# A change to a kernel

A Trainium2 kernel in raw Bass. Each change is traced through the code before it is run; then its result is given, and at the end why.

## The inputs

From the reference program:

~~~python
D_MODEL = 1024
BATCH = 1
SEQ = 2048
DEPTH = 1
CHUNK = 64
N_META = 16
PREFIX_LEN = 128
HEAD_DIM = 64
A_HEADS = 8
A_KV_HEADS = 2
A_GROUP = A_HEADS // A_KV_HEADS
WINDOW = 128
WINDOW_CHUNKS = WINDOW // CHUNK
B_HEADS = 8
Q_BLOCK = 128
D_MIX = (A_HEADS + B_HEADS) * HEAD_DIM
N_BUCKETS = 32
MAX_DISTANCE = 128
N_GROUPS = 4
EXPERTS_PER_GROUP = 8
N_EXPERTS = N_GROUPS * EXPERTS_PER_GROUP
TOP_K_IN_GROUP = 2
D_EXPERT = 512
MOE_BLOCK = 128
LN_EPS = 1e-5
DN_ALPHA = (2 * DEPTH) ** 0.25
DN_BETA = (8 * DEPTH) ** -0.25
N_IN = 2 * A_HEADS * 0 + A_HEADS * HEAD_DIM + 2 * A_KV_HEADS * HEAD_DIM + 3 * B_HEADS * HEAD_DIM + B_HEADS
kernel_name = "hybrid_swa_sink_fox_hmoe_block"
_drawn_inputs = setup_inputs
def setup_inputs(seed: int = 0) -> dict:
    key = jax.random.key(seed)
    ks = jax.random.split(key, 24)
    f32 = jnp.float32
    def nrm(k, shape, scale):
        return jax.random.normal(k, shape, f32) * scale
    return {
        'x': nrm(ks[0], (BATCH, SEQ, D_MODEL), 1.0),
        'meta': nrm(ks[1], (N_META, D_MODEL), 1.0),
        'ln_in_g': 1.0 + nrm(ks[2], (D_MODEL,), 0.02),
        'ln_in_b': nrm(ks[3], (D_MODEL,), 0.02),
        'rel_bias': nrm(ks[4], (N_BUCKETS, A_HEADS), 0.5),
        'w_in': nrm(ks[5], (DEPTH, D_MODEL, N_IN), D_MODEL ** -0.5),
        'b_f': jnp.linspace(1.0, 6.0, B_HEADS, dtype=f32)[None, :] + nrm(ks[6], (DEPTH, B_HEADS), 0.1),
        'sinks': nrm(ks[7], (DEPTH, A_HEADS), 0.5),
        'w_o': nrm(ks[8], (DEPTH, D_MIX, D_MODEL), D_MIX ** -0.5 * DN_BETA),
        'ln1_g': 1.0 + nrm(ks[9], (DEPTH, D_MODEL), 0.02),
        'ln1_b': nrm(ks[10], (DEPTH, D_MODEL), 0.02),
        'w_rg': nrm(ks[11], (DEPTH, D_MODEL, N_GROUPS), D_MODEL ** -0.5),
        'b_rg': nrm(ks[12], (DEPTH, N_GROUPS), 0.01),
        'w_re': nrm(ks[13], (DEPTH, D_MODEL, N_EXPERTS), D_MODEL ** -0.5),
        'b_re': nrm(ks[14], (DEPTH, N_EXPERTS), 0.01),
        'w_e_gate': nrm(ks[15], (DEPTH, N_EXPERTS, D_MODEL, D_EXPERT), D_MODEL ** -0.5),
        'w_e_up': nrm(ks[16], (DEPTH, N_EXPERTS, D_MODEL, D_EXPERT), D_MODEL ** -0.5),
        'w_e_down': nrm(ks[17], (DEPTH, N_EXPERTS, D_EXPERT, D_MODEL), D_EXPERT ** -0.5 * DN_BETA),
        'ln2_g': 1.0 + nrm(ks[18], (DEPTH, D_MODEL), 0.02),
        'ln2_b': nrm(ks[19], (DEPTH, D_MODEL), 0.02),
    }
def setup_inputs(seed=0):
    import zlib
    import numpy as np
    out = dict(_drawn_inputs(seed))
    spreads = {}
    factors = {'meta': 8.022,
     'sinks': 64.0,
     'b_rg': 7.108,
     'b_re': 19.711,
     'ln2_g': 8.469,
     'ln2_b': 8.271}
    for name, (base, spread) in spreads.items():
        noise = np.random.default_rng([zlib.crc32(name.encode()), seed]).standard_normal(out[name].shape)
        drawn = base * np.exp(spread * noise) if base else spread * noise
        out[name] = __import__('jax').numpy.asarray(drawn.astype(out[name].dtype))
    for name, factor in factors.items():
        out[name] = (out[name] * factor).astype(out[name].dtype)
    return out
~~~

## The kernel

This version passes the check below. Parts that the changes do not touch are left out, as marked.

~~~python
from contextlib import ExitStack
import concourse.bass as bass
from concourse import mybir
ALU = mybir.AluOpType
ACT = mybir.ActivationFunctionType
AX = mybir.AxisListType
F32 = mybir.dt.float32
F32R = mybir.dt.float32r
I32 = mybir.dt.int32
U32 = mybir.dt.uint32
P = 128
D = 1024
KT = D // P
SEQ = 2048
META = 16
TOK = SEQ + META
TILES = SEQ // P
HD = 64
A_HEADS = 8
A_KV = 2
# ... lines 21 to 29 left out
N_GROUPS = 4
PER_GROUP = 8
N_EXPERTS = N_GROUPS * PER_GROUP
D_EXPERT = 512
# ... lines 34 to 43 left out
def wait(engine, sem, value):
    if isinstance(value, int) and value <= 0:
        return
    engine.wait_ge(sem, value)
# ... lines 48 to 52 left out
    def sb(self, name, shape, dt=F32):
        return self.ctx.enter_context(self.nc.sbuf_tensor(f"{self.phase}_{name}", shape, dt))
    def ps(self, name, shape, dt=F32):
        return self.ctx.enter_context(self.nc.psum_tensor(f"{self.phase}_{name}", shape, dt))
    def sem(self, name):
        self.cleared.append(self.nc.alloc_semaphore(name=f"{self.phase}_{name}"))
        return self.cleared[-1]
# ... lines 60 to 65 left out
def row_broadcast(ap, parts):
    return bass.AP(ap.tensor, ap.offset, [[0, parts]] + [list(x) for x in ap.ap])
def phase_project(nc, sems, ident, t, gates):
    with ExitStack() as ctx:
        m = Space(nc, ctx, "proj", sems)
        gain = m.sb("gain", [P, D])
        shift = m.sb("shift", [P, D])
# ... lines 73 to 84 left out
        GW = GROUP_CHUNKS * P
        w_raw = m.sb("w_raw", [P, 2, KT, GW])
        w_hi = m.sb("w_hi", [P, 2, KT, GW], F32R)
        w_lo = m.sb("w_lo", [P, 2, KT, GW], F32R)
# ... lines 89 to 101 left out
        const_in = m.sem("const_in")
# ... lines 103 to 105 left out
        w_in = [m.sem(f"w_in{i}") for i in range(2)]
# ... lines 107 to 116 left out
        w_high = m.sem("w_high")
        w_split = m.sem("w_split")
# ... lines 119 to 167 left out
            def body(sb, first, last):
                for g in range(GROUPS):
                    if g + 1 < GROUPS:
                        load_w(sb, g + 1)
                    elif not last:
                        load_w(sb + 1, 0)
                    if g < 4 and not last:
                        load_x(tile_slot(sb + 1, g), x_rows(sb + 1, g), P)
# ... lines 176 to 227 left out
        def _(act):
# ... lines 229 to 236 left out
            def norm(tile, rows):
                n, slot, use = tile
                x, nm = xt[0:rows, slot], nmean[0:rows, slot:slot + 1]
                act.wait_ge(x_in[slot], 16 * (use + 1))
                wait(act, h_ready, n - 1)
                nc.scalar.activation(junk[0:rows], x, ACT.Copy, scale=-1.0 / D, accum_out=nm).then_inc(averaged, 1)
                act.wait_ge(averaged, n + 1)
                nc.scalar.activation(junk[0:rows], x, ACT.Square, bias=nm,
                                     accum_out=ssq[0:rows, slot:slot + 1]).then_inc(squared, 1)
                act.wait_ge(squared, n + 1)
                nc.scalar.activation(std[0:rows, slot:slot + 1], ssq[0:rows, slot:slot + 1], ACT.Sqrt,
                                     scale=1.0 / D, bias=eps[0:rows, :]).then_inc(rooted, 1)
# ... lines 249 to 303 left out
        def _(dve):
# ... lines 305 to 309 left out
            def norm(tile, rows):
                n, slot, use = tile
                dve.wait_ge(rooted, n + 1)
                nc.vector.reciprocal(rstd[0:rows, slot:slot + 1], std[0:rows, slot:slot + 1]).then_inc(scaled, 1)
                wait(dve, h_stored[slot], 16 * (use if slot else use - 1))
                wait(dve, transposed, n - 1)
                nc.vector.scalar_tensor_tensor(out=hrow[0:rows, slot], in0=xt[0:rows, slot],
                                               scalar=nmean[0:rows, slot:slot + 1], in1=gain[0:rows],
                                               op0=ALU.add, op1=ALU.mult).then_inc(normed, 1)
                dve.wait_ge(scaled, n + 1)
                dve.wait_ge(normed, n + 1)
                nc.vector.scalar_tensor_tensor(out=hrow[0:rows, slot], in0=hrow[0:rows, slot],
                                               scalar=rstd[0:rows, slot:slot + 1], in1=shift[0:rows],
                                               op0=ALU.mult, op1=ALU.add).then_inc(h_ready, 1)
# ... lines 324 to 368 left out
        def _(pe):
# ... lines 370 to 377 left out
            def products(out, whi, wlo, hhi, hlo):
                for k in range(KT):
                    nc.tensor.matmul(out, whi[:, k], hhi[:, k], start=k == 0, stop=False)
                    nc.tensor.matmul(out, whi[:, k], hlo[:, k], start=False, stop=False)
                    last = nc.tensor.matmul(out, wlo[:, k], hhi[:, k], start=False, stop=k == KT - 1)
                return last
# ... lines 384 to 387 left out
            def body(sb, first, last):
# ... lines 389 to 391 left out
                def turn_v(vi, c):
                    pe.wait_ge(chunk_out, CPS * sb + c + 1)
                    wait(pe, v_ready, 5 * sb + vi)
                    for j in range(4):
                        done = nc.tensor.transpose(ps_v[:, j * P:(j + 1) * P], vT[:, vi % 2, j * P:(j + 1) * P], ident[:])
                    done.then_inc(v_turned, 1)
                pe.wait_ge(hT_split, 1 + 4 * (sb + 1))
                for c in range(CPS):
# ... lines 400 to 408 left out
                    if first and (c in meta_chunks or c == CHUNKS):
                        i = meta_chunks.index(c) if c != CHUNKS else 10
                        done = products(ps_meta[:, i * META:(i + 1) * META], whi, wlo, mT_hi[:], mT_lo[:])
# ... lines 412 to 419 left out
                if first:
# ... lines 421 to 425 left out
                    for i in range(4):
                        done = nc.tensor.transpose(ps_v[0:META, i * P:(i + 1) * P],
# ... lines 428 to 447 left out
def phase_window(nc, sems, ident, t, gates):
    with ExitStack() as ctx:
        m = Space(nc, ctx, "win", sems)
        PREV = META + CHUNK
        SPAN = PREV + P
# ... lines 453 to 513 left out
        summed = m.sem("summed")
# ... lines 515 to 528 left out
        def is_tile(n, number):
            return isinstance(n, int) and n == number
        def before(n, slot, use):
            return n - 1, 1 - slot, use if slot else use - 1
        def after(n, slot, use):
            return n + 1, 1 - slot, use + 1 if slot else use
# ... lines 535 to 539 left out
        def _(sp):
# ... lines 541 to 554 left out
            def load(n, slot, use):
                if not is_tile(n, TILES - 1):
                    load_queries(*after(n, slot, use))
                wait(sp, pv_used, 2 * (n - 1))
                sp.dma_start(v_cur[:, slot], t["v"][bass.ds(META + n * P, P), 0:A_KV * HD]).then_inc(v_in[slot], 16)
                sp.dma_start(v_prev[0:META, slot], t["v"][0:META, 0:A_KV * HD]).then_inc(v_in[slot], 16)
                start = 0 if is_tile(n, 0) else n * P - CHUNK
                sp.dma_start(v_prev[META:PREV, slot],
                             t["v"][bass.ds(META + start, CHUNK), 0:A_KV * HD]).then_inc(v_in[slot], 16)
# ... lines 564 to 596 left out
        def _(act):
# ... lines 598 to 621 left out
            def copy_outputs(n, slot, use):
                for kv in range(A_KV):
                    act.wait_ge(pv_used, 2 * n + kv + 1)
                    wait(act, o_turned, 2 * n - 1 + kv)
                    nc.scalar.activation(oT[0:HD, kv], ps_o[kv][0:HD], ACT.Copy).then_inc(oT_out, 1)
# ... lines 627 to 649 left out
        def _(dve):
# ... lines 651 to 663 left out
            for kv in range(A_KV):
                dve.wait_ge(k_high, 2 * (kv + 1))
                for (src, dst), (_, high) in zip(windows(kv, k_lo), windows(kv, k_hi)):
                    nc.vector.tensor_tensor(dst, src, high.bitcast(F32), ALU.subtract).then_inc(k_split, 1)
            def queries_low(n, slot, use):
                dve.wait_ge(q_high, n + 1)
                nc.vector.tensor_tensor(q_two[HD:P, slot], q_raw[HD:P, slot], q_two[HD:P, slot].bitcast(F32),
                                        ALU.subtract).then_inc(q_split, 1)
            def add_bias(n, slot, use, half):
# ... lines 673 to 687 left out
                if half == 1:
                    wait(dve, sink_exp, n - 1)
                    nc.vector.tensor_tensor(gap[:, slot], sink[:], top[:, slot], ALU.subtract).then_inc(gapped, 1)
# ... lines 691 to 694 left out
            def sums(n, slot, use):
                dve.wait_ge(probs, A_HEADS * (n + 1))
                dve.wait_ge(sink_exp, n + 1)
                nc.vector.tensor_tensor(inv[:, slot], total[:, slot], esink[:, slot], ALU.add).then_inc(summed, 1)
                dve.wait_ge(summed, n + 1)
# ... lines 700 to 713 left out
            nc.vector.tensor_tensor(forget[:], fa[:], fm[:], ALU.subtract).then_inc(dstep, 1)
# ... lines 715 to 739 left out
        def _(pe):
# ... lines 741 to 744 left out
            def scores(n, slot, use):
                pe.wait_ge(q_split, n + 1)
                for h in range(A_HEADS):
# ... lines 748 to 752 left out
                    done = nc.tensor.matmul(out, q_two[:, slot, h], window_of(k_lo, kv, n), start=False, stop=True)
                    if h % 2:
                        done.then_inc(s_done, 1)
            def turn(n, slot, use, i):
# ... lines 757 to 760 left out
                for j, h in enumerate(heads):
                    out = ps_pT[:, i % 2, j * P:(j + 1) * P]
                    if i % 2 == 0:
                        done = nc.tensor.transpose(out[0:PREV], s[:, slot, h, 0:PREV], ident[:])
                    else:
                        done = nc.tensor.transpose(out, s[:, slot, h, PREV:SPAN], ident[:])
                done.then_inc(p_turned, 1)
            def values(n, slot, use, kv):
# ... lines 769 to 773 left out
                cols = slice(kv * HD, (kv + 1) * HD)
                nc.tensor.matmul(ps_o[kv][0:HD], v_prev[0:PREV, slot, cols], pT[0:PREV, 2 * kv], start=True, stop=False)
                nc.tensor.matmul(ps_o[kv][0:HD], v_cur[:, slot, cols], pT[:, 2 * kv + 1], start=False, stop=True
                                 ).then_inc(pv_used, 1)
            def turn_back(n, slot, use):
                for kv in range(A_KV):
                    pe.wait_ge(oT_out, 2 * n + kv + 1)
                    for j in range(4):
                        done = nc.tensor.transpose(ps_o[kv][:, j * P:(j + 1) * P], oT[:, kv, j * P:(j + 1) * P], ident[:])
                    done.then_inc(o_turned, 1)
# ... lines 784 to 790 left out
            def body(n, slot, use):
                scores(n, slot, use)
                if not is_tile(n, 0):
                    if not is_tile(n, 1):
                        turn_back(*before(*before(n, slot, use)))
                    attend(*before(n, slot, use))
                if is_tile(n, TILES - 1):
                    turn_back(*before(n, slot, use))
                    attend(n, slot, use)
                    turn_back(n, slot, use)
# ... lines 801 to 817 left out
def phase_forget(nc, sems, ident, t):
    with ExitStack() as ctx:
# ... lines 820 to 824 left out
        S_BANKS, T_BANKS = 3, 3
        P_SLOTS = 4
# ... lines 827 to 883 left out
        summed = m.sem("summed")
# ... lines 885 to 912 left out
        def _(sp):
            def body(pair, last):
                for u in range(2):
                    head = 2 * pair + u
                    row = u * HD + pair * P
                    cols = bass.ds(A_KV * HD + row, HD)
# ... lines 919 to 927 left out
                    if isinstance(pair, int) and head == 0:
                        sp.wait_ge(v_tail, 1)
                    sp.dma_start(v_raw[:, 0:TILES], t["v"][0:SEQ, cols].rearrange("(b p) d -> p b d", p=P)
                                 ).then_inc(v_in, 16)
                    sp.dma_start(v_raw[0:META, TILES], t["v"][SEQ:TOK, cols]).then_inc(v_in, 16)
                    wait(sp, biased, CHS * (pair - 1) + CHS // 2 * (u + 1) + 1)
                    sp.dma_start(ncum[:, u], row_broadcast(t["ncum"][bass.ds(head, 1), :].squeeze(0), P)
# ... lines 935 to 937 left out
        def _(pool):
# ... lines 939 to 943 left out
            def split_low(pair, u):
                head = 2 * pair + u
                pool.wait_ge(k_high, head + 1)
                nc.gpsimd.tensor_tensor(k_lo[:, u], k_raw[:], k_hi[:, u].bitcast(F32), ALU.subtract).then_inc(k_split, 1)
                pool.wait_ge(k_split, head + 1)
                pool.wait_ge(q_high, head + 1)
                nc.gpsimd.tensor_tensor(q_two[HD:P, u], q_raw[HD:P], q_two[HD:P, u].bitcast(F32),
                                        ALU.subtract).then_inc(q_split, 1)
                pool.wait_ge(q_split, head + 1)
                pool.wait_ge(v_high, head + 1)
                nc.gpsimd.tensor_tensor(v_lo[:, u], v_raw[:], v_hi[:, u].bitcast(F32), ALU.subtract).then_inc(v_split, 1)
# ... lines 955 to 958 left out
            def body(pair, last):
                split_low(pair, 1)
                store(pair, 0)
                if not last:
                    split_low(pair + 1, 0)
                store(pair, 1)
# ... lines 965 to 969 left out
        def _(act):
            def split_high(pair, u):
# ... lines 972 to 974 left out
                nc.scalar.activation(k_hi[:, u], k_raw[:], ACT.Copy).then_inc(k_high, 1)
                act.wait_ge(q_in, 32 * (head + 1))
                nc.scalar.activation(q_two[:, u], q_raw[:], ACT.Copy).then_inc(q_high, 1)
                act.wait_ge(v_in, 32 * (head + 1))
                wait(act, pv_group, GRS * (pair - 1) + GRS // 2 * (u + 1))
                nc.scalar.activation(v_hi[:, u], v_raw[:], ACT.Copy).then_inc(v_high, 1)
            def exponentials(pair, n, piece, first, width):
                slot = n % SLOTS
                if piece == 0:
                    act.wait_ge(maxed, TILES2 * pair + n + 1)
                    wait(act, summed, TILES2 * pair + n + 1 - 2 * SLOTS)
                done = nc.scalar.activation(s[:, slot, first:first + width], s[:, slot, first:first + width], ACT.Exp,
                                            bias=ntop[:, slot:slot + 1], accum_out=total[:, n % (2 * SLOTS), piece:piece + 1])
                done.then_inc(probs, 1)
            def probabilities_high(pair, number, blocks):
                act.wait_ge(p_turned, GRS * pair + number + 1)
                wait(act, pv_group, GRS * pair + number + 1 - P_SLOTS)
                cols = slice(0, len(blocks) * P)
                nc.scalar.activation(pT_hi[:, number % P_SLOTS, cols], ps_pT[number % T_BANKS][:, cols],
                                     ACT.Copy).then_inc(pT_high, 1)
            def copy_output(pair, number):
# ... lines 996 to 1000 left out
                nc.scalar.activation(oT[0:HD, n % 2], ps_o[n % 2][0:HD, 0:P], ACT.Copy).then_inc(oT_out, 1)
# ... lines 1002 to 1018 left out
            nc.scalar.activation(future_r[:], future[:], ACT.Copy).then_inc(masks_ready, 1)
            nc.scalar.activation(ident_r[:], ident[:], ACT.Copy).then_inc(masks_ready, 1)
# ... lines 1021 to 1023 left out
        def _(dve):
# ... lines 1025 to 1045 left out
            def probabilities_low(pair, number, blocks):
                dve.wait_ge(pT_high, GRS * pair + number + 1)
                slot, cols = number % P_SLOTS, slice(0, len(blocks) * P)
                nc.vector.tensor_tensor(pT_lo[:, slot, cols], ps_pT[number % T_BANKS][:, cols],
                                        pT_hi[:, slot, cols].bitcast(F32),
                                        ALU.subtract).then_inc(pT_split, 1)
            def outputs_of(pair, number):
# ... lines 1053 to 1058 left out
                nc.vector.tensor_reduce(inv[:, slot:slot + 1], total[:, n % (2 * SLOTS), 0:len(pieces(n))],
                                        AX.X, ALU.add).then_inc(summed, 1)
                dve.wait_ge(summed, TILES2 * pair + n + 1)
# ... lines 1062 to 1068 left out
            def body(pair, last):
                for _, work in steps():
                    for what, n, (number, *rest) in work:
                        if what == "scores":
                            add_bias(pair, n, number, *rest)
                        else:
                            probabilities_low(pair, number, *rest)
                            outputs_of(pair, number - BACK)
                for number in range(GRS, GRS + BACK):
                    outputs_of(pair, number - BACK)
# ... lines 1079 to 1083 left out
        def _(pe):
            def scores(pair, n, number, key, width):
# ... lines 1086 to 1095 left out
                done = nc.tensor.matmul(bank[:, 0:width], q, k_lo[:, u, key:key + width], start=False,
                                        stop=masked >= key + width)
                if masked < key + width:
                    done = nc.tensor.matmul(bank[:, masked - key:width], ident_r[:],
                                            future_r[:, masked - P * i:key + width - P * i], start=False, stop=True)
                done.then_inc(s_done, 1)
            def turn(pair, n, number, blocks):
# ... lines 1103 to 1105 left out
                for j, (_, key, width) in enumerate(blocks):
                    done = nc.tensor.transpose(ps_pT[number % T_BANKS][0:width, j * P:(j + 1) * P],
                                               s[:, n % SLOTS, key:key + width], ident[:])
                done.then_inc(p_turned, 1)
            def values(pair, number):
# ... lines 1111 to 1119 left out
                for j, (b, _, width) in enumerate(blocks):
# ... lines 1121 to 1125 left out
                    done = nc.tensor.matmul(out, v_lo[0:width, u, b], high, start=False, stop=b == i + 1)
                done.then_inc(pv_group, 1)
# ... lines 1128 to 1133 left out
            def body(pair, last):
                for _, work in steps():
                    for what, n, item in work:
                        if what == "scores":
                            scores(pair, n, *item)
                        else:
                            turn(pair, n, *item)
                            turn_back(pair, item[0] - BACK)
                            values(pair, item[0] - PRODUCTS)
                for number in range(GRS, GRS + BACK):
                    turn_back(pair, number - BACK)
                    values(pair, number - PRODUCTS)
            pe.wait_ge(zeroed, T_BANKS + 1)
            pe.wait_ge(masks_ready, 2)
            head_pairs(pe, body)
def phase_mix(nc, sems, ident, t, logits):
    with ExitStack() as ctx:
        m = Space(nc, ctx, "mix", sems)
# ... lines 1152 to 1158 stand in the diff
        b_router = m.sb("b_router", [P, NR])
        eps = m.sb("eps", [P, 1])
        o = m.sb("o", [P, 2, D])
        h = m.sb("h", [P, 2, D])
        oT_hi = m.sb("oT_hi", [P, 2, KT, P], F32R)
        oT_lo = m.sb("oT_lo", [P, 2, KT, P], F32R)
        r = m.sb("r", [P, 2, D])
        h1 = m.sb("h1", [P, 2, D])
        junk = m.sb("junk", [P, D])
        h1T = m.sb("h1T", [P, KT, P])
        nmean = m.sb("nmean", [P, 2])
        ssq = m.sb("ssq", [P, 2])
        std = m.sb("std", [P, 2])
        rstd = m.sb("rstd", [P, 2])
        ps_oT = m.ps("ps_oT", [P, KT, P])
# ... lines 1174 to 1182 stand in the diff
        h_in = [m.sem(f"h_in{i}") for i in range(2)]
        o_turned = m.sem("o_turned")
        oT_high = m.sem("oT_high")
        oT_split = m.sem("oT_split")
        mixed = m.sem("mixed")
        summed = m.sem("summed")
        averaged = m.sem("averaged")
        squared = m.sem("squared")
# ... lines 1191 to 1197 left out
        routed = m.sem("routed")
        logits_ready = m.sem("logits_ready")
        block = ctx.enter_context(nc.Block())
        def tiles(engine, body):
            body(0, 0, 0)
            body(1, 1, 0)
            with engine.Fori(1, TILES // 2 - 1) as pair:
                body(2 * pair, 0, pair)
# ... lines 1206 to 1233 stand in the diff
            nc.gpsimd.memset(eps[:], EPS).then_inc(eps_ready, 1)
            def store(n, slot, use):
                pool.wait_ge(h1_ready, n + 1)
                pool.dma_start(t["h1"][bass.ds(n * P, P), :], h1[:, slot]).then_inc(h1_stored[slot], 16)
            tiles(pool, store)
            for i in range(2):
# ... lines 1240 to 1248 stand in the diff
                nc.scalar.activation(oT_hi[:, slot], ps_oT[:], ACT.Copy).then_inc(oT_high, 1)
            def norm(n, slot, use):
                nm = nmean[:, slot:slot + 1]
                act.wait_ge(summed, n + 1)
                wait(act, h1_ready, n - 1)
                nc.scalar.activation(junk[:], r[:, slot], ACT.Copy, scale=-1.0 / D, accum_out=nm).then_inc(averaged, 1)
                act.wait_ge(averaged, n + 1)
                nc.scalar.activation(junk[:], r[:, slot], ACT.Square, bias=nm,
                                     accum_out=ssq[:, slot:slot + 1]).then_inc(squared, 1)
                act.wait_ge(squared, n + 1)
                nc.scalar.activation(std[:, slot:slot + 1], ssq[:, slot:slot + 1], ACT.Sqrt,
                                     scale=1.0 / D, bias=eps[:]).then_inc(rooted, 1)
            def copy_h1T(n, slot, use):
                act.wait_ge(h1_turned, n + 1)
                wait(act, routed, n)
# ... lines 1264 to 1283 stand in the diff
            def residual(n, slot, use):
                dve.wait_ge(h_in[slot], 16 * (use + 1))
                dve.wait_ge(mixed, n + 1)
                nc.vector.scalar_tensor_tensor(out=r[:, slot], in0=h[:, slot], scalar=ALPHA, in1=ps_mix[:],
                                               op0=ALU.mult, op1=ALU.add).then_inc(summed, 1)
            def norm(n, slot, use):
                dve.wait_ge(rooted, n + 1)
                nc.vector.reciprocal(rstd[:, slot:slot + 1], std[:, slot:slot + 1]).then_inc(scaled, 1)
                wait(dve, h1_stored[slot], 16 * use)
                wait(dve, h1_turned, n - 1)
                nc.vector.scalar_tensor_tensor(out=h1[:, slot], in0=r[:, slot], scalar=nmean[:, slot:slot + 1],
                                               in1=gain[:], op0=ALU.add, op1=ALU.mult).then_inc(normed, 1)
                dve.wait_ge(scaled, n + 1)
                dve.wait_ge(normed, n + 1)
                nc.vector.scalar_tensor_tensor(out=h1[:, slot], in0=h1[:, slot], scalar=rstd[:, slot:slot + 1],
                                               in1=shift[:], op0=ALU.mult, op1=ALU.add).then_inc(h1_ready, 1)
            def keep_logits(n, slot, use):
# ... lines 1301 to 1316 stand in the diff
        def _(pe):
            def turn_o(n, slot, use):
                pe.wait_ge(o_in[slot], 16 * (use + 1))
                wait(pe, oT_split, n)
# ... lines 1321 to 1357 stand in the diff
LEAST_PAIRS = 2 * SEQ // P // 2
def phase_route(nc, sems, ident, t, logits, route):
    with ExitStack() as ctx:
        m = Space(nc, ctx, "route", sems)
        T, G, E, X = TILES, N_GROUPS, PER_GROUP, N_EXPERTS
        left_g = m.sb("left_g", [P, G])
        left_x = m.sb("left_x", [P, X])
        before = m.sb("before", [P, P])
# ... lines 1366 to 1418 left out
        def _(pool):
# ... lines 1420 to 1435 left out
            constant(nc.gpsimd.affine_select(out=before[:], in_=ones[:], compare_op=ALU.is_gt, fill=0.0, base=0,
# ... lines 1437 to 1441 left out
            for i in range(2):
                pool.wait_ge(rows_ready, i + 1)
                for n in range(T):
                    pool.indirect_dma_start(out=t["row_token"], out_offset=bass.IndirectOffsetOnAxis(
                        ap=route["row"][i][:, n:n + 1], axis=0), in_=(token, second)[i][:, n:n + 1], in_offset=None
# ... lines 1447 to 1455 left out
        def _(dve):
# ... lines 1457 to 1473 left out
            v.tensor_tensor(gcand[:], gl, wide(gmax[:], G), ALU.subtract).then_inc(to_exp, 1)
# ... lines 1475 to 1477 left out
            then(v.tensor_scalar(hide[:], group[:], 1.0, -NEG, ALU.subtract, ALU.mult))
            for g in range(G):
                cols = slice(g * E, (g + 1) * E)
                v.tensor_tensor(el[:, :, cols], xl[:, :, cols], group[:, :, g:g + 1].to_broadcast([P, T, E]), ALU.mult)
            then(v.memset(first[:], 0.0))
            for g in range(G):
                cols = slice(g * E, (g + 1) * E)
                last = v.tensor_tensor(el[:, :, cols], el[:, :, cols], hide[:, :, g:g + 1].to_broadcast([P, T, E]), ALU.add)
# ... lines 1486 to 1496 left out
            v.tensor_tensor(den[:], top[1][:], top[0][:], ALU.subtract).then_inc(to_exp, 1)
# ... lines 1498 to 1500 left out
            then(v.tensor_tensor(route["gate"][0][:], den[:], gweight[:], ALU.mult))
            then(v.tensor_tensor(route["gate"][1][:], route["gate"][0][:], ratio[:], ALU.mult))
# ... lines 1503 to 1509 left out
            then(v.tensor_tensor(blocks[:], ends[:], blocks[:], ALU.subtract))
# ... lines 1511 to 1513 left out
            for i in range(2):
                then(v.tensor_tensor(cand[:], place[:], pick[i][:], ALU.mult))
                then(v.tensor_reduce(row_f[:], cand[:], AX.X, ALU.add))
                v.tensor_copy(route["row"][i][:], row_f[:]).then_inc(rows_ready, 1)
# ... lines 1518 to 1521 left out
            v.tensor_copy(route["expert"][:, 0:ROWS], expert_f[:])
            v.memset(route["expert"][:, ROWS:], 0)
            v.memset(route["fresh"][:, ROWS:], 0)
            v.memset(route["tokens"][:, ROWS:], float(NOBODY))
            v.memset(route["codes"][:, ROWS:], float(NOBODY))
            v.memset(route["fresh"][:, 0:1], 1)
            then(v.tensor_tensor(route["fresh"][:, 1:ROWS], expert_f[:, 1:ROWS], expert_f[:, 0:ROWS - 1], ALU.not_equal))
            then(v.tensor_scalar(pairs_i[:], ends[0:1, X - 1:X], float(1 - 2 * LEAST_PAIRS), None, ALU.add))
            then(v.tensor_scalar(route["more_pairs"][:], pairs_i[:], 1, None, ALU.arith_shift_right))
            dve.wait_ge(tok_turned, 1)
            codes = route["codes"][:, 0:ROWS]
            then(v.tensor_copy(codes, ps_tok[:, 0:ROWS]))
            then(v.tensor_scalar(route["tokens"][:, 0:ROWS], codes, float(SEQ), float(-SEQ), ALU.is_ge, ALU.mult))
            then(v.tensor_tensor(route["tokens"][:, 0:ROWS], route["tokens"][:, 0:ROWS], codes, ALU.add))
        @block.tensor
        def _(pe):
# ... lines 1538 to 1540 left out
            nc.tensor.matmul(ps_rank[:].rearrange("p t x -> p (t x)"), before[:], flat, start=True, stop=True)
# ... lines 1542 to 1545 left out
def phase_experts(nc, sems, ident, t, route):
    with ExitStack() as ctx:
        m = Space(nc, ctx, "moe", sems)
        DT = D_EXPERT // P
        RING = 4
        w_raw = m.sb("w_raw", [P, KT, 2, D_EXPERT])
        d_raw = m.sb("d_raw", [P, DT, D])
        w_hi = m.sb("w_hi", [P, RING, 2 * D_EXPERT], F32R)
        w_lo = m.sb("w_lo", [P, RING, 2 * D_EXPERT], F32R)
# ... lines 1555 to 1612 left out
        def block_pairs(engine, body):
            more = engine.value_load(route["more_pairs"][0:1, 0:1], min_val=0, max_val=ROWS // 2 - LEAST_PAIRS)
# ... lines 1615 to 1623 left out
        def is_block(b, number):
            return isinstance(b, int) and b == number
        def before(b, slot, use):
            return b - 1, 1 - slot, use if slot else use - 1
        def after(b, slot, use):
            return b + 1, 1 - slot, use + 1 if slot else use
        @block.sync
        def _(sp):
            def look_up(b):
                return (sp.value_load(route["expert"][0:1, bass.ds(b, 1)], min_val=0, max_val=N_EXPERTS - 1),
                        sp.value_load(route["fresh"][0:1, bass.ds(b, 1)], min_val=0, max_val=1))
            def fetch_gate_up(b):
                expert, fresh = look_up(b)
                for half in range(2):
                    ks = slice(half * KT // 2, (half + 1) * KT // 2)
                    wait(sp, *gu_count(b - 1, KT // 2 * (half + 1) - 1))
                    wait(sp, *gu_count(b - 1, GU_POOL[half]))
                    for j, name in enumerate(("w_e_gate", "w_e_up")):
                        src = t[name][0, bass.ds(expert, 1)].squeeze(0).rearrange("(k p) n -> p k n", p=P)
                        sp.dma_start(w_raw[:, ks, j], src[:, ks], cond=fresh).then_inc(gu_in[half], 16)
            def fetch_down(b):
# ... lines 1645 to 1647 left out
                for half in range(2):
                    ks = slice(half * DT // 2, (half + 1) * DT // 2)
# ... lines 1650 to 1652 left out
            def body(b, slot, use):
                fetch_gate_up(b + 1)
                fetch_down(b)
            block_pairs(sp, body)
        @block.gpsimd
        def _(pool):
# ... lines 1659 to 1672 left out
            def gu_low(b, k):
                pool.wait_ge(gu_high, KT * b + k + 1)
                nc.gpsimd.tensor_tensor(w_lo[:, k % RING], w_raw[:, k].rearrange("p j n -> p (j n)"),
                                        w_hi[:, k % RING].bitcast(F32), ALU.subtract).then_inc(gu_split_pool, GU_STEP)
            def dn_low(b, k):
                pool.wait_ge(dn_high, DT * b + k + 1)
                nc.gpsimd.tensor_tensor(d_lo[:, k], d_raw[:, k], d_hi[:, k].bitcast(F32),
                                        ALU.subtract).then_inc(dn_split_pool, DN_STEP)
# ... lines 1681 to 1687 left out
            def body(b, slot, use):
# ... lines 1689 to 1691 left out
                if not is_block(b, 0):
                    gather(*after(b, slot, use))
# ... lines 1694 to 1713 left out
        def _(act):
            def gu_highs(b, ks):
                for k in ks:
# ... lines 1717 to 1719 left out
                    nc.scalar.activation(w_hi[:, k % RING], w_raw[:, k].rearrange("p j n -> p (j n)"),
                                         ACT.Copy).then_inc(gu_high, 1)
            def dn_highs(b):
                for k in range(DT):
# ... lines 1724 to 1726 left out
                    nc.scalar.activation(d_hi[:, k], d_raw[:, k], ACT.Copy).then_inc(dn_high, 1)
            def x_high(b, slot):
                act.wait_ge(x_turned, b + 1)
                wait(act, gu_used, KT * (b - 1))
                nc.scalar.activation(xT_hi[:, slot], ps_x[:], ACT.Copy).then_inc(xT_high, 1)
# ... lines 1732 to 1735 left out
            def hidden_high(b):
                act.wait_ge(h_turned, b + 1)
                wait(act, dn_used, DT * b)
                nc.scalar.activation(hT_hi[:], ps_h[:], ACT.Copy).then_inc(hT_high, 1)
            def output(b, slot, use):
                act.wait_ge(dn_used, DT * (b + 1))
                wait(act, y_stored[slot], 16 * use)
                nc.scalar.activation(y[:, slot], ps_y[:], ACT.Copy).then_inc(y_copied, 1)
            x_high(0, 0)
            def body(b, slot, use):
                gu_highs(b, range(0, KT // 2))
                if not is_block(b, 0):
                    if not is_block(b, 1):
                        output(b - 2, slot, use - 1)
                    hidden_high(b - 1)
                gu_highs(b, range(KT // 2, KT))
                if not is_block(b, 0):
                    dn_highs(b - 1)
                swish(b)
                x_high(b + 1, 1 - slot)
# ... lines 1756 to 1761 left out
        def _(dve):
# ... lines 1763 to 1770 left out
            def gu_lows(b, ks):
                for k in ks:
                    if k in GU_DVE:
                        dve.wait_ge(gu_high, KT * b + k + 1)
                        nc.vector.tensor_tensor(w_lo[:, k % RING], w_raw[:, k].rearrange("p j n -> p (j n)"),
                                                w_hi[:, k % RING].bitcast(F32), ALU.subtract).then_inc(gu_split_dve, 1)
            def dn_lows(b):
                for k in DN_DVE:
                    dve.wait_ge(dn_high, DT * b + k + 1)
                    nc.vector.tensor_tensor(d_lo[:, k], d_raw[:, k], d_hi[:, k].bitcast(F32),
                                            ALU.subtract).then_inc(dn_split_dve, 1)
            def x_low(b, slot):
                dve.wait_ge(xT_high, b + 1)
                nc.vector.tensor_tensor(xT_lo[:, slot], ps_x[:], xT_hi[:, slot].bitcast(F32), ALU.subtract).then_inc(xT_split, 1)
# ... lines 1785 to 1790 left out
            def hidden_low(b):
                dve.wait_ge(hT_high, b + 1)
                nc.vector.tensor_tensor(hT_lo[:], ps_h[:], hT_hi[:].bitcast(F32), ALU.subtract).then_inc(hT_split, 1)
            def body(b, slot, use):
                if not is_block(b, 0):
                    pick_index(*after(b, slot, use))
                gu_lows(b, range(0, KT // 2))
                if not is_block(b, 0):
                    hidden_low(b - 1)
                gu_lows(b, range(KT // 2, KT))
                if not is_block(b, 0):
                    dn_lows(b - 1)
                    pick_code(*before(b, slot, use))
                swish(b)
                x_low(b + 1, 1 - slot)
# ... lines 1806 to 1813 left out
        def _(pe):
            def gate_up(b, slot):
                pe.wait_ge(xT_split, b + 1)
                wait(pe, hidden, b)
                for k in range(KT):
                    wait(pe, *gu_count(b, k))
                    for j in range(2):
                        out, cols = ps_gu[:, j], slice(j * D_EXPERT, (j + 1) * D_EXPERT)
                        nc.tensor.matmul(out, xT_hi[:, slot, k], w_hi[:, k % RING, cols], start=k == 0, stop=False)
                        nc.tensor.matmul(out, xT_hi[:, slot, k], w_lo[:, k % RING, cols], start=False, stop=False)
                        done = nc.tensor.matmul(out, xT_lo[:, slot, k], w_hi[:, k % RING, cols],
                                                start=False, stop=k == KT - 1)
                    done.then_inc(gu_used, 1)
            def down(b):
                pe.wait_ge(hT_split, b + 1)
                wait(pe, y_copied, b)
                for k in range(DT):
                    wait(pe, *dn_count(b, k))
                    for j in range(D // 512):
                        out, cols = ps_y[:, j * 512:(j + 1) * 512], slice(j * 512, (j + 1) * 512)
                        nc.tensor.matmul(out, hT_hi[:, k], d_hi[:, k, cols], start=k == 0, stop=False)
                        nc.tensor.matmul(out, hT_hi[:, k], d_lo[:, k, cols], start=False, stop=False)
                        done = nc.tensor.matmul(out, hT_lo[:, k], d_hi[:, k, cols], start=False, stop=k == DT - 1)
                    done.then_inc(dn_used, 1)
            def turn_x(b, slot, use):
                pe.wait_ge(x_in[slot], 16 * (use + 1))
                wait(pe, xT_split, b)
                for k in range(KT):
                    done = nc.tensor.transpose(ps_x[:, k], x[:, slot, k * P:(k + 1) * P], ident[:])
                done.then_inc(x_turned, 1)
            def turn_hidden(b):
                pe.wait_ge(hidden, b + 1)
                wait(pe, hT_split, b)
                for k in range(DT):
                    done = nc.tensor.transpose(ps_h[:, k], hid[:, k * P:(k + 1) * P], ident[:])
                done.then_inc(h_turned, 1)
            turn_x(0, 0, 0)
            def body(b, slot, use):
                gate_up(b, slot)
                turn_x(*after(b, slot, use))
                if not is_block(b, 0):
                    down(b - 1)
                turn_hidden(b)
            pairs = block_pairs(pe, body)
            down(2 * pairs - 1)
def phase_combine(nc, sems, t, route):
    with ExitStack() as ctx:
        m = Space(nc, ctx, "out", sems)
        gain = m.sb("gain", [P, D])
        shift = m.sb("shift", [P, D])
# ... lines 1864 to 1874 left out
        const_in = m.sem("const_in")
# ... lines 1876 to 1897 left out
        def is_tile(n, number):
            return isinstance(n, int) and n == number
        def after(n, slot, use):
            return n + 1, 1 - slot, use + 1 if slot else use
        @block.sync
        def _(sp):
            sp.dma_start(gain[:], row_broadcast(t["ln2_g"][0], P)).then_inc(const_in, 16)
            sp.dma_start(shift[:], row_broadcast(t["ln2_b"][0], P)).then_inc(const_in, 16)
            def load(n, slot, use):
                wait(sp, based, n - 1)
                sp.dma_start(h1[:, slot], t["h1"][bass.ds(n * P, P), :]).then_inc(h1_in[slot], 16)
                wait(sp, added, n - 1)
                for i, y in enumerate((y0, y1)):
                    sp.dma_start(y[:, slot], t["y"][bass.ds(i * SEQ + n * P, P), :]).then_inc(y_in[slot], 16)
# ... lines 1912 to 1929 left out
            def body(n, slot, use):
                if not is_tile(n, TILES - 1):
                    scale_base(*after(n, slot, use))
                nm = nmean[:, slot:slot + 1]
                act.wait_ge(added, n + 1)
                wait(act, ready, n - 1)
                nc.scalar.activation(junk[:], base[:, slot], ACT.Copy, scale=-1.0 / D, accum_out=nm).then_inc(averaged, 1)
                act.wait_ge(averaged, n + 1)
                nc.scalar.activation(junk[:], base[:, slot], ACT.Square, bias=nm,
                                     accum_out=ssq[:, slot:slot + 1]).then_inc(squared, 1)
                act.wait_ge(squared, n + 1)
                nc.scalar.activation(std[:, slot:slot + 1], ssq[:, slot:slot + 1], ACT.Sqrt, scale=1.0 / D,
                                     bias=eps[:]).then_inc(rooted, 1)
# ... lines 1943 to 1956 left out
            def body(n, slot, use):
                if not is_tile(n, TILES - 1):
                    add_experts(*after(n, slot, use))
                dve.wait_ge(rooted, n + 1)
                nc.vector.reciprocal(rstd[:, slot:slot + 1], std[:, slot:slot + 1]).then_inc(scaled, 1)
                wait(dve, stored[slot], 16 * use)
                nc.vector.scalar_tensor_tensor(out=out[:, slot], in0=base[:, slot], scalar=nmean[:, slot:slot + 1],
                                               in1=gain[:], op0=ALU.add, op1=ALU.mult).then_inc(normed, 1)
                dve.wait_ge(scaled, n + 1)
                dve.wait_ge(normed, n + 1)
                nc.vector.scalar_tensor_tensor(out=out[:, slot], in0=out[:, slot], scalar=rstd[:, slot:slot + 1],
                                               in1=shift[:], op0=ALU.mult, op1=ALU.add).then_inc(ready, 1)
            tiles(dve, body)
def hybrid_block_kernel(nc, t):
    with ExitStack() as ctx:
# ... lines 1972 to 1976 left out
        ident = ctx.enter_context(nc.sbuf_tensor("ident", [P, P], F32))
# ... lines 1978 to 1986 left out
        route = {"row": [keep.sb(f"row{i}", [P, TILES], I32) for i in range(2)],
# ... lines 1988 to 2014 left out
~~~

## The check

Each version is built for the chip and then run in the instruction-level simulator with its race detector on. The run must end, and the outputs must be finite and agree with the reference within bounds. A version can fail by a data race, a semaphore race, a deadlock, NaN or inf, wrong values, a read of memory that it has not written, or a refusal by the build. The simulator fills memory that was never written with NaN and refuses most reads of bytes that still belong to an earlier tile.

## Change 1, to the kernel above

~~~diff
--- before.py
+++ after.py
@@ -1152,7 +1152,7 @@
         NR = N_GROUPS + N_EXPERTS
         gain = m.sb("gain", [P, D])
         shift = m.sb("shift", [P, D])
-        w_raw = m.sb("w_raw", [P, 2, D])
+        w_raw = m.sb("w_raw", [P, KT, D])
         w_hi = m.sb("w_hi", [P, KT, D], F32R)
         w_lo = m.sb("w_lo", [P, KT, D], F32R)
         w_router = m.sb("w_router", [P, KT, NR])
@@ -1174,9 +1174,10 @@
         ps_mix = m.ps("ps_mix", [P, D])
         ps_hT = m.ps("ps_hT", [P, KT, P])
         ps_router = m.ps("ps_router", [P, 512])
-        const_in = m.sem("const_in")
+        norm_in = m.sem("norm_in")
+        router_in = m.sem("router_in")
         eps_ready = m.sem("eps_ready")
-        w_in = [m.sem(f"w_in{i}") for i in range(2)]
+        w_in = m.sem("w_in")
         w_high = m.sem("w_high")
         w_split = m.sem("w_split")
         o_in = [m.sem(f"o_in{i}") for i in range(2)]
@@ -1206,28 +1207,33 @@
                 body(2 * pair + 1, 1, pair)
             body(TILES - 2, 0, TILES // 2 - 1)
             body(TILES - 1, 1, TILES // 2 - 1)
-        def is_tile(n, number):
-            return isinstance(n, int) and n == number
+        def is_tile(n, *numbers):
+            return isinstance(n, int) and n in numbers
         def before(n, slot, use):
             return n - 1, 1 - slot, use if slot else use - 1
         def after(n, slot, use):
             return n + 1, 1 - slot, use + 1 if slot else use
         @block.sync
         def _(sp):
-            def load(n, slot, use):
+            def load_o(n, slot):
                 wait(sp, o_turned, n - 1)
                 sp.dma_start(o[:, slot], t["o"][bass.ds(n * P, P), :]).then_inc(o_in[slot], 16)
+            def load_h(n, slot):
                 wait(sp, summed, n - 1)
                 sp.dma_start(h[:, slot], t["h"][bass.ds(n * P, P), :]).then_inc(h_in[slot], 16)
-            sp.dma_start(gain[:], row_broadcast(t["ln1_g"][0], P)).then_inc(const_in, 16)
-            sp.dma_start(shift[:], row_broadcast(t["ln1_b"][0], P)).then_inc(const_in, 16)
-            sp.dma_start(w_router[:, :, 0:N_GROUPS], t["w_rg"][0].rearrange("(k p) n -> p k n", p=P)).then_inc(const_in, 16)
-            sp.dma_start(w_router[:, :, N_GROUPS:], t["w_re"][0].rearrange("(k p) n -> p k n", p=P)).then_inc(const_in, 16)
-            sp.dma_start(b_router[:, 0:N_GROUPS], row_broadcast(t["b_rg"][0], P)).then_inc(const_in, 16)
-            sp.dma_start(b_router[:, N_GROUPS:], row_broadcast(t["b_re"][0], P)).then_inc(const_in, 16)
+            def load(n, slot, use):
+                if not is_tile(n, 0):
+                    load_o(n, slot)
+                load_h(n, slot)
+            load_o(0, 0)
             for k in range(KT):
-                wait(sp, w_split, k - 1)
-                sp.dma_start(w_raw[:, k % 2], t["w_o"][0, k * P:(k + 1) * P, :]).then_inc(w_in[k % 2], 16)
+                sp.dma_start(w_raw[:, k], t["w_o"][0, k * P:(k + 1) * P, :]).then_inc(w_in, 16)
+            sp.dma_start(gain[:], row_broadcast(t["ln1_g"][0], P)).then_inc(norm_in, 16)
+            sp.dma_start(shift[:], row_broadcast(t["ln1_b"][0], P)).then_inc(norm_in, 16)
+            sp.dma_start(w_router[:, :, 0:N_GROUPS], t["w_rg"][0].rearrange("(k p) n -> p k n", p=P)).then_inc(router_in, 16)
+            sp.dma_start(w_router[:, :, N_GROUPS:], t["w_re"][0].rearrange("(k p) n -> p k n", p=P)).then_inc(router_in, 16)
+            sp.dma_start(b_router[:, 0:N_GROUPS], row_broadcast(t["b_rg"][0], P)).then_inc(router_in, 16)
+            sp.dma_start(b_router[:, N_GROUPS:], row_broadcast(t["b_re"][0], P)).then_inc(router_in, 16)
             tiles(sp, load)
         @block.gpsimd
         def _(pool):
@@ -1240,9 +1246,6 @@
                 pool.wait_ge(h1_stored[i], 16 * TILES // 2)
         @block.scalar
         def _(act):
-            for k in range(KT):
-                act.wait_ge(w_in[k % 2], 16 * (k // 2 + 1))
-                nc.scalar.activation(w_hi[:, k], w_raw[:, k % 2], ACT.Copy).then_inc(w_high, 1)
             def turned_high(n, slot, use):
                 act.wait_ge(o_turned, n + 1)
                 wait(act, mixed, n - 1)
@@ -1264,20 +1267,20 @@
                 nc.scalar.activation(h1T[:], ps_hT[:], ACT.Copy).then_inc(h1T_ready, 1)
             act.wait_ge(eps_ready, 1)
             turned_high(0, 0, 0)
+            for k in range(KT):
+                act.wait_ge(w_in, 16 * (k + 1))
+                nc.scalar.activation(w_hi[:, k], w_raw[:, k], ACT.Copy).then_inc(w_high, 1)
             def body(n, slot, use):
                 if not is_tile(n, TILES - 1):
                     turned_high(*after(n, slot, use))
+                norm(n, slot, use)
                 if not is_tile(n, 0):
                     copy_h1T(*before(n, slot, use))
-                norm(n, slot, use)
                 if is_tile(n, TILES - 1):
                     copy_h1T(n, slot, use)
             tiles(act, body)
         @block.vector
         def _(dve):
-            for k in range(KT):
-                dve.wait_ge(w_high, k + 1)
-                nc.vector.tensor_tensor(w_lo[:, k], w_raw[:, k % 2], w_hi[:, k].bitcast(F32), ALU.subtract).then_inc(w_split, 1)
             def turned_low(n, slot, use):
                 dve.wait_ge(oT_high, n + 1)
                 nc.vector.tensor_tensor(oT_lo[:, slot], ps_oT[:], oT_hi[:, slot].bitcast(F32), ALU.subtract).then_inc(oT_split, 1)
@@ -1301,16 +1304,21 @@
                 dve.wait_ge(routed, n + 1)
                 nc.vector.tensor_tensor(logits[:, bass.ds(n, 1), :].squeeze(1), ps_router[:, 0:NR], b_router[:],
                                         ALU.add).then_inc(logits_ready, 1)
-            dve.wait_ge(const_in, 96)
             turned_low(0, 0, 0)
+            for k in range(KT):
+                dve.wait_ge(w_high, k + 1)
+                nc.vector.tensor_tensor(w_lo[:, k], w_raw[:, k], w_hi[:, k].bitcast(F32), ALU.subtract).then_inc(w_split, 1)
+            dve.wait_ge(norm_in, 32)
+            dve.wait_ge(router_in, 64)
             def body(n, slot, use):
                 if not is_tile(n, TILES - 1):
                     turned_low(*after(n, slot, use))
+                if not is_tile(n, 0, 1):
+                    keep_logits(*before(*before(n, slot, use)))
                 residual(n, slot, use)
-                if not is_tile(n, 0):
-                    keep_logits(*before(n, slot, use))
                 norm(n, slot, use)
                 if is_tile(n, TILES - 1):
+                    keep_logits(*before(n, slot, use))
                     keep_logits(n, slot, use)
             tiles(dve, body)
         @block.tensor
@@ -1321,37 +1329,56 @@
                 for k in range(KT):
                     done = nc.tensor.transpose(ps_oT[:, k], o[:, slot, k * P:(k + 1) * P], ident[:])
                 done.then_inc(o_turned, 1)
-            def mix(n, slot, use):
-                pe.wait_ge(oT_split, n + 1)
-                wait(pe, summed, n)
-                for c in range(D // 512):
-                    out, cols = ps_mix[:, c * 512:(c + 1) * 512], slice(c * 512, (c + 1) * 512)
-                    for k in range(KT):
-                        nc.tensor.matmul(out, oT_hi[:, slot, k], w_hi[:, k, cols], start=k == 0, stop=False)
-                        nc.tensor.matmul(out, oT_hi[:, slot, k], w_lo[:, k, cols], start=False, stop=False)
-                        done = nc.tensor.matmul(out, oT_lo[:, slot, k], w_hi[:, k, cols], start=False, stop=k == KT - 1)
+            def products(slot, c, k):
+                out, cols = ps_mix[:, c * 512:(c + 1) * 512], slice(c * 512, (c + 1) * 512)
+                nc.tensor.matmul(out, oT_hi[:, slot, k], w_hi[:, k, cols], start=k == 0, stop=False)
+                nc.tensor.matmul(out, oT_hi[:, slot, k], w_lo[:, k, cols], start=False, stop=False)
+                return nc.tensor.matmul(out, oT_lo[:, slot, k], w_hi[:, k, cols], start=False, stop=k == KT - 1)
+            def mix(n, slot, c):
+                if c == 0:
+                    pe.wait_ge(oT_split, n + 1)
+                    wait(pe, summed, n)
+                for k in range(KT):
+                    done = products(slot, c, k)
+                if c == D // 512 - 1:
+                    done.then_inc(mixed, 1)
+            def mix_first(slot):
+                pe.wait_ge(oT_split, 1)
+                for k in range(KT):
+                    pe.wait_ge(w_split, k + 1)
+                    for c in range(D // 512):
+                        done = products(slot, c, k)
                 done.then_inc(mixed, 1)
-            def route(n, slot, use):
+            def turn_h1(n, slot, use):
                 pe.wait_ge(h1_ready, n + 1)
                 wait(pe, h1T_ready, n)
                 for k in range(KT):
                     done = nc.tensor.transpose(ps_hT[:, k], h1[:, slot, k * P:(k + 1) * P], ident[:])
                 done.then_inc(h1_turned, 1)
+            def router(n):
                 pe.wait_ge(h1T_ready, n + 1)
                 wait(pe, logits_ready, n)
                 for k in range(KT):
                     done = nc.tensor.matmul(ps_router[:, 0:NR], h1T[:, k], w_router[:, k], start=k == 0, stop=k == KT - 1)
                 done.then_inc(routed, 1)
+            def body(n, slot, use):
+                if not is_tile(n, 0, TILES - 1):
+                    turn_o(*after(n, slot, use))
+                if is_tile(n, 0):
+                    mix_first(slot)
+                    turn_o(*after(n, slot, use))
+                else:
+                    mix(n, slot, 0)
+                    if not is_tile(n, 1):
+                        router(n - 2)
+                    mix(n, slot, 1)
+                    turn_h1(*before(n, slot, use))
+                if is_tile(n, TILES - 1):
+                    router(n - 1)
+                    turn_h1(n, slot, use)
+                    router(n)
             turn_o(0, 0, 0)
-            pe.wait_ge(w_split, KT)
-            def body(n, slot, use):
-                if not is_tile(n, TILES - 1):
-                    turn_o(*after(n, slot, use))
-                mix(n, slot, use)
-                if not is_tile(n, 0):
-                    route(*before(n, slot, use))
-                if is_tile(n, TILES - 1):
-                    route(n, slot, use)
+            pe.wait_ge(router_in, 64)
             tiles(pe, body)
 ROWS = 64
 NOBODY = 4 * SEQ
~~~

### Trace

1. The hunks in order.
 - `w_raw` goes from `[P, 2, D]` to `[P, KT, D]`.
 - `const_in` becomes `norm_in` and `router_in`, and the list `w_in[0..1]` becomes one semaphore `w_in`.
 - `is_tile` takes several numbers.
 - On SP, `load` splits into `load_o` and `load_h`, `load_o(0, 0)` goes first, the eight weight DMAs lose `wait(sp, w_split, k - 1)`, and the constants follow.
 - On ACT, the `w_hi` loop moves after `turned_high(0)` and waits on `w_in`; `norm` goes before `copy_h1T`.
 - On DVE, the `w_lo` loop moves after `turned_low(0)`, and `keep_logits` moves to two tiles back.
 - On PE, there are `products`, a half-tile `mix`, `mix_first`, `turn_h1`, `router` and a new `body`, touching `ps_mix`, `ps_oT`, `ps_hT` and `ps_router`.

2. SBUF space. Each D-wide fp32 row is 4 KiB, so `w_raw` grows from 8 to 32 KiB per partition. `w_hi` and `w_lo` add 64, `gain` and `shift` 8, and `o`, `h`, `oT_hi`, `oT_lo`, `r`, `h1` 48 together. `junk` and `h1T` add 8. That is 160 KiB plus about 1.3 KiB of small tiles, and kept tiles such as `ident` (512 bytes) lie outside. The Trainium skill's SBUF page gives about 208 KiB usable, so a margin of tens of KiB remains. PSUM declarations do not change: 2 + 2 + 2 + 1 banks.

3. Weight loads. SP now issues `sp.dma_start(w_raw[:, k], ...).then_inc(w_in, 16)` for k = 0..7 with no wait between them. Slots no longer repeat, so dropping the `w_split` wait leaves no overwrite of `w_raw`: each of the eight rows is written once. Removing that wait also removes what limited the transfers in flight.

4. The consumer of those loads is `act.wait_ge(w_in, 16 * (k + 1))` followed by the copy of `w_raw[:, k]`. For k = 0 the threshold is 16. Does 16 mean that load 0 has landed? Eight transfers can each contribute up to 16 to the same counter. For instance, 15 increments from load 0 and one from load 1 make 16 while one engine's share of load 0 is missing. For k = 3, 64 can be made from parts of loads 0 to 7.
 The Trainium skill's DMA page states this case: with two DMAs in flight on one semaphore, a wait for 16·(k+1) can pass before DMA k has fully landed, and it asks for one semaphore per in-flight slot. Issue from the same SP queue gives no completion order, by the same page. Only k = 7, with threshold 128, is the full total.

5. Did the old code have the same exposure? The old load k waited for `w_split` to reach k - 1, which means the data of load k - 2 had been consumed, and it used `w_in[k % 2]`. One semaphore therefore had at most one load in flight, and `16 * (k // 2 + 1)` could be met only by that load. The new form loses that property. Nothing else orders load k before the copy: `turned_high(0)` depends only on `o_in[0]`. The suspicion stays open as a fault for k = 0..6.

6. The constants. `norm_in` gets two increments of 16 and is waited at 32; `router_in` gets four and is waited at 64 by both DVE and PE. Each wait is for the full total, so no partial sum meets it. DVE reads `gain`, `shift` and `b_router` after both, and PE reads `w_router` after `pe.wait_ge(router_in, 64)`. This closes.

7. Loads of `o` and `h`. `load_o(0, 0)` increments `o_in[0]` once, and `load(0)` skips it through `is_tile(n, 0)`. Tile 2 waits for `o_turned` 1 before the next increment of `o_in[0]`, and PE waits for 16 and then 32. `load_h(2)` waits for `summed` 1. One load per slot is in flight, so these counts are sound.

8. PE start. `turn_o(0)`, then `mix_first`: `oT_split` 1, then `w_split` k + 1 for each k. `products` for c = 0 and c = 1 alternate, but c selects columns 0–511 or 512–1023, each a 2 KiB bank of `ps_mix`. The start flag at k = 0 therefore clears only that group's bank. The last product increments `mixed` to 1. `turn_o(1)` then waits for `oT_split` 1, already met. ACT's `w_hi` loop and DVE's `w_lo` loop run before their tile 1 work, and neither needs anything from `turn_o(1)`. No cycle forms here.

9. Tile 1. `turn_o(2)` needs `oT_split` 2. `mix(1, 1, 0)` needs `summed` 1, made by `residual(0)` on DVE. `router` is skipped; `mix(1, 1, 1)` makes `mixed` 2. `turn_h1(0)` needs `h1_ready` 1, then ACT does `norm(1)` (`summed` 2) and `copy_h1T(0)` (`h1_turned` 1). DVE does `turned_low(2)`, `residual(1)`, `norm(1)`. All advance.

10. A middle trip, n = 4. `router(2)` waits for `h1T_ready` 3 and `logits_ready` 2. ACT makes 3 in its body 3, after PE's `turn_h1(2)` in PE's body 3, and DVE makes 2 in its body 3 through `keep_logits(1)`. DVE's body 4 waits for `routed` 3 before `residual(4)`, which needs `mixed` 5; PE produces these in that order. `norm(4)` on DVE needs `h1_turned` 3, given by `turn_h1(2)`, before it rewrites `h1` slot 0.

11. The last tile, n = 15. PE runs `mix(15, 1, 0)`, `router(13)`, `mix(15, 1, 1)`, `turn_h1(14)`, `router(14)`, `turn_h1(15)`, `router(15)`. `router(14)` wants `logits_ready` 14, supplied by DVE's `keep_logits(13)`. `router(15)` wants 15, supplied by `keep_logits(14)` after `norm(15)`. `norm(15)` wants `h1_turned` 14. ACT's `copy_h1T(15)` wants `routed` 15, given by `router(14)`. The tail ends.

12. Reuse of shared buffers. `copy_h1T(n)` waits for `routed` n, so `router(n - 1)` has finished with `h1T`. `turn_h1(n)` waits for `h1T_ready` n before rewriting `ps_hT`. `router(n)` waits for `logits_ready` n before rewriting `ps_router`. Both halves of `mix` are covered by `summed` n taken at c = 0. ACT's `norm(n)` rewrites `nmean` only after `h1_ready` n - 1. These close.

13. Ranking. Step 4 is the only fault found. It is met early in the mix phase, at ACT's first `w_in` wait, and the structure is present whatever the loop timings. It has two faces: a semaphore whose thresholds several unordered increments can meet, and the resulting read of `w_raw[:, k]` not ordered after its DMA. The wait itself is reached before the copy that follows it, so the forecast is a semaphore race on `w_in`, with a data race on `w_raw` as the next possibility.

Verdict before the run: it fails with a semaphore race (chance of passing: 7 in 100).

### Result

The version failed with a semaphore race.

~~~text
SemaphoreRace: Activation (I-15344) waits for semaphore $104 mix_w_in >= 16, which can be met by SP (I-15238) (incremented it to 16) and also by SP (I-15245) (incremented it to 128): on hardware the wait may pass after either.
~~~

## Why change 1 failed

Another version passed the same check. Against the failing version:

~~~diff
--- before.py
+++ after.py
@@ -1177,7 +1177,7 @@
         norm_in = m.sem("norm_in")
         router_in = m.sem("router_in")
         eps_ready = m.sem("eps_ready")
-        w_in = m.sem("w_in")
+        w_in = [m.sem(f"w_in{k}") for k in range(KT)]
         w_high = m.sem("w_high")
         w_split = m.sem("w_split")
         o_in = [m.sem(f"o_in{i}") for i in range(2)]
@@ -1227,7 +1227,7 @@
                 load_h(n, slot)
             load_o(0, 0)
             for k in range(KT):
-                sp.dma_start(w_raw[:, k], t["w_o"][0, k * P:(k + 1) * P, :]).then_inc(w_in, 16)
+                sp.dma_start(w_raw[:, k], t["w_o"][0, k * P:(k + 1) * P, :]).then_inc(w_in[k], 16)
             sp.dma_start(gain[:], row_broadcast(t["ln1_g"][0], P)).then_inc(norm_in, 16)
             sp.dma_start(shift[:], row_broadcast(t["ln1_b"][0], P)).then_inc(norm_in, 16)
             sp.dma_start(w_router[:, :, 0:N_GROUPS], t["w_rg"][0].rearrange("(k p) n -> p k n", p=P)).then_inc(router_in, 16)
@@ -1268,7 +1268,7 @@
             act.wait_ge(eps_ready, 1)
             turned_high(0, 0, 0)
             for k in range(KT):
-                act.wait_ge(w_in, 16 * (k + 1))
+                act.wait_ge(w_in[k], 16)
                 nc.scalar.activation(w_hi[:, k], w_raw[:, k], ACT.Copy).then_inc(w_high, 1)
             def body(n, slot, use):
                 if not is_tile(n, TILES - 1):
~~~

Change 1 puts all eight weight loads on one semaphore, `sp.dma_start(w_raw[:, k], ...).then_inc(w_in, 16)`, and drops `wait(sp, w_split, k - 1)`. SP therefore issues eight DMAs whose completions nothing orders among themselves. ACT's first wait on that semaphore is `act.wait_ge(w_in, 16 * (k + 1))` with k = 0, that is, 16.

Eight increments of 16 total 128. In program order load 0 takes the count to 16 and load 7 to 128. The message names these two ends, I-15238 and I-15245, as increments that can meet the wait at I-15344, so 16 does not identify load 0.

The rule comes from the message and from the Trainium skill's DMA page, which says that two DMAs in flight on one semaphore can satisfy a wait before the earlier one has fully landed, and asks for one semaphore per in-flight slot.

In the earlier kernel two `w_in` semaphores and the `w_split` wait left one load in flight on each.

The repair gives each load `w_in[k]`, with a single increment of 16, and waits for 16 on it. That is a cure, because only load k can supply the count. A chip would be harmed too: by that page, stale words of `w_raw[:, k]` can be copied into `w_hi`.

The trace in hindsight. The forecast was right. Step 4 decided it, and step 5 named what had protected the old loop: the `w_split` wait together with alternating semaphores. The result settles step 4's open question for the threshold 16. The thresholds 32 to 112 are likely faulty in the same way, but the message does not name them. The data race that step 13 ranked second was not reported; it has the same cause, and the passing version removes it.

To carry over. When a change removes the wait that throttled a loop of DMAs and merges their semaphores into one, check each threshold below the full total: where nothing orders the loads' completions, only the total shows that a particular load has landed, so each load in flight that is waited for on its own needs its own semaphore.
